# A change to a kernel

A Trainium2 kernel in Tile. Each change is traced through the code before it is run; then its result is given, and at the end why.

## The inputs

From the reference program:

~~~python
D_MODEL = 1024
BATCH = 1
SEQ = 1024
DEPTH = 2
DEC_BATCH = 8
DEC_SEQ = 1
PAST_LEN = 512
PAGE_SIZE = 128
N_MIXERS = 2
N_A_LAYERS = (DEPTH + 1) // 2
N_B_LAYERS = DEPTH // 2
CHUNK = 128
D_SGU = D_MODEL
SGU_GROUPS = 8
SGU_GROUP_DIM = D_SGU // SGU_GROUPS
N_HEADS = 8
HEAD_DIM = D_MODEL // N_HEADS
N_KV_HEADS = 2
KV_GROUP = N_HEADS // N_KV_HEADS
N_IDX_HEADS = 8
IDX_DIM = 64
TOPK_MAX = 256
Q_BLOCK = 128
Q_COLS = N_HEADS * HEAD_DIM
KV_COLS = N_KV_HEADS * HEAD_DIM
QI_COLS = N_IDX_HEADS * IDX_DIM
PROJ_B = Q_COLS + 2 * KV_COLS + QI_COLS + IDX_DIM + N_IDX_HEADS
D_FF = 2816
CONV_W = 3
ALPHA = (2 * DEPTH) ** 0.25
BETA = (8 * DEPTH) ** -0.25
LN_EPS = 1e-5
N_MOD = 6
kernel_name = 'hybrid_sgu_dsa_convglu_step'
~~~

The reference program's inputs, by name, type and shape:

~~~text
x_prompt: float32 [1, 1024, 1024]
x_sample: float32 [8, 1, 1024]
cache_k: float32 [1, 40, 128, 2, 128]
cache_v: float32 [1, 40, 128, 2, 128]
cache_kidx: float32 [1, 40, 128, 64]
state_conv: float32 [2, 8, 2, 2816]
page_table: int32 [8, 4]
c_prompt: float32 [1, 1024]
c_sample: float32 [8, 1024]
w_ada: float32 [2, 1024, 6144]
b_ada: float32 [2, 6144]
ln_g: float32 [2, 2, 1024]
ln_b: float32 [2, 2, 1024]
sgu_w_in: float32 [1, 1024, 2048]
sgu_b_in: float32 [1, 2048]
sgu_norm_g: float32 [1, 1024]
sgu_norm_b: float32 [1, 1024]
sgu_w_s: float32 [1, 8, 128, 128]
sgu_b_s: float32 [1, 8, 128]
sgu_w_out: float32 [1, 1024, 1024]
dsa_w_in: float32 [1, 1024, 2120]
dsa_w_out: float32 [1, 1024, 1024]
ffn_w_up: float32 [2, 1024, 5632]
ffn_conv_w: float32 [2, 3, 2816]
ffn_conv_b: float32 [2, 2816]
ffn_w_down: float32 [2, 2816, 1024]
~~~

## The kernel

This version passes the check below. Parts that the changes do not touch are left out, as marked.

~~~python
from collections import deque
from contextlib import ExitStack
import concourse.bass as bass
import concourse.tile as tile
from concourse import mybir
from concourse._compat import with_exitstack
F32 = mybir.dt.float32
F32R = mybir.dt.float32r
I32 = mybir.dt.int32
BF = mybir.dt.bfloat16
AF = mybir.ActivationFunctionType
OP = mybir.AluOpType
AX = mybir.AxisListType
D = 1024
KT = 8
NPT = 1024
NB = 8
T = NPT + NB
F = 2816
FT = 22
ALPHA = 4.0 ** 0.25
EPS = 1e-5
CH = [(0, 384), (384, 384), (768, 264)]
NEG = -1.0e30
BIG = 3.0e38
SCALE = 128 ** -0.5
KEEP_P = 256
KEEP_S = 128
NS = 513
SLOT = 1032
# ... lines 31 to 37 left out
):
    nc = tc.nc
    V, A, G, PE, SP = nc.vector, nc.scalar, nc.gpsimd, nc.tensor, nc.sync
    big = ctx.enter_context(tc.tile_pool(name="big", bufs=1))
    rpool = ctx.enter_context(tc.tile_pool(name="rp", bufs=1))
    tp = ctx.enter_context(tc.tile_pool(name="tp", bufs=1))
    wp = ctx.enter_context(tc.tile_pool(name="wp", bufs=4))
    raws = ctx.enter_context(tc.tile_pool(name="raws", bufs=3))
    sm = ctx.enter_context(tc.tile_pool(name="sm", bufs=1))
    dram = ctx.enter_context(tc.tile_pool(name="dram", bufs=1, space=bass.MemoryType.DRAM))
    psum = ctx.enter_context(tc.tile_pool(name="psum", bufs=4, space=bass.MemoryType.PSUM))
    if MANUAL:
        ctx.enter_context(tc.manual_schedule())
    BUFS = {"T": 13, "P": 2, "E": 2}
    def Tt(name, dt=F32, tag="T", n=SLOT):
        return tp.tile([128, n], dt, name=name, tag=tag, bufs=BUFS[tag])
    def bank(tag="A"):
        return psum.tile([128, 512], F32, name="ps" + tag, tag="ps" + tag)
    def mm(out, l, r, start, stop):
        PE.matmul(out, l, r, start=start, stop=stop)
    def mm3(out, w, x, first, last):
        mm(out, w[0], x[0], first, False)
        mm(out, w[0], x[1], False, False)
        mm(out, w[1], x[0], False, last)
    def mm3m(out, w, x, first, last):
        mm(out, w[0], x[0], first, False)
        mm(out, w[1], x[0], False, False)
        mm(out, w[0], x[1], False, last)
    def f(ap):
        return ap.bitcast(F32)
    def split(hi, lo, src, e_hi, e_lo):
        if e_hi == "A":
            A.activation(hi, src, AF.Copy)
        elif e_hi == "G":
            G.tensor_scalar(hi, src, 1.0, 0.0, op0=OP.mult, op1=OP.add)
        else:
            V.tensor_copy(hi, src)
        (V if e_lo == "V" else G).tensor_tensor(lo, src, f(hi), op=OP.subtract)
    def load_w(src, cols, pool=None, eng="GG"):
        n = KT * cols
        raw = raws.tile([128, SLOT], F32, name="raw", tag="raw")
        SP.dma_start(raw[:, :n].rearrange("p (k c) -> p k c", k=KT), src.rearrange("(k p) c -> p k c", p=128))
        if pool:
            hi, lo = Tt("whi", F32R, pool), Tt("wlo", F32R, pool)
        else:
            hi = wp.tile([128, SLOT], F32R, name="whi", tag="W")
            lo = wp.tile([128, SLOT], F32R, name="wlo", tag="W")
        split(hi[:, :n], lo[:, :n], raw[:, :n], eng[0], eng[1])
        return (hi[:, :n].rearrange("p (k c) -> p k c", k=KT), lo[:, :n].rearrange("p (k c) -> p k c", k=KT))
    def load_rows(src, pool=None, eng="GG"):
        raw = raws.tile([128, SLOT], F32, name="raw", tag="raw")
        SP.dma_start(raw[:, :1024], src)
        if pool:
            hi, lo = Tt("whi", F32R, pool), Tt("wlo", F32R, pool)
        else:
            hi = wp.tile([128, SLOT], F32R, name="whi", tag="W")
            lo = wp.tile([128, SLOT], F32R, name="wlo", tag="W")
        split(hi[:, :1024], lo[:, :1024], raw[:, :1024], eng[0], eng[1])
        return hi, lo
    Hh = big.tile([128, KT, T], F32R, name="Hh")
    Hl = big.tile([128, KT, T], F32R, name="Hl")
    fq = deque()
    def pump(n=1):
        for _ in range(n):
            if fq:
                fq.popleft()()
    def drain():
        while fq:
            fq.popleft()()
    def dense(w, cols, c, tag="A"):
        c0, n = CH[c]
        b = bank(tag)
        for k in range(KT):
            mm3(b[:cols, :n], (w[0][:, k, :cols], w[1][:, k, :cols]), (Hh[:, k, c0:c0 + n], Hl[:, k, c0:c0 + n]),
                k == 0, k == KT - 1)
        return b
    def blocks_of(c):
        return [[0, 1, 2], [3, 4, 5], [6, 7, 8]][c]
    def ntok(j):
        return 128 if j < 8 else 8
    ident = sm.tile([128, 128], F32, name="ident")
    V.memset(ident, 1.0)
    G.affine_select(out=ident, in_=ident, pattern=[[-1, 128]], compare_op=OP.is_equal, fill=0.0, base=0,
                    channel_multiplier=1)
    mhalf = sm.tile([128, 1], F32, name="mhalf")
    V.memset(mhalf, -0.5)
    def tr(out, in_):
        PE.transpose(out, in_, ident[:in_.shape[0], :in_.shape[0]])
# ... lines 126 to 129 left out
    SCT = sm.tile([128, KT, 32], F32, name="SCT", tag="x1")
# ... lines 131 to 135 left out
    MOD = [sm.tile([128, 48, 9], F32, name=f"MOD{l}") for l in range(2)]
# ... lines 137 to 143 left out
    PROW = Tt("prow", tag="E")
# ... lines 145 to 153 left out
    NPAR = r
    pLNG, pLNB, pBADA, pSBI, pSNG, pSNB, pCW, pCB = starts
    PAR = sm.tile([128, NPAR], F32, name="PAR")
# ... lines 157 to 161 left out
    def ada_round(L, r, mk):
        st = {}
        def step(k):
            if k == 0:
                st["b"] = bank("B")
            rw = [mk(), mk()]
            for half in range(2):
                SP.dma_start(rw[half][:, :1024],
                             w_ada[L, k * 128:(k + 1) * 128, 2048 * r + 1024 * half:2048 * r + 1024 * half + 1024])
            for g in range(4):
                PE.matmul(st["b"][32 * g:32 * g + 32, :512], SCT[:, k, :], rw[g // 2][:, (g % 2) * 512:(g % 2 + 1) * 512],
                          start=(k == 0), stop=(k == KT - 1), skip_group_check=True)
        def fin():
            S = mk()
            A.activation(S[:, :512], st["b"], AF.Copy)
            b2 = bank("B")
            for j in range(4):
                tr(b2[:, j * 128:(j + 1) * 128], S[:, j * 128:(j + 1) * 128])
            bb = PAR[:, pBADA + L * 48 + 16 * r:pBADA + L * 48 + 16 * r + 16].rearrange("p (g j) -> p g j", j=4)
            mo = MOD[L][:, 16 * r:16 * r + 16, :].rearrange("p (g j) c -> p g j c", j=4)
            src = b2.rearrange("p (j g c) -> p g j c", j=4, g=4)
            for g in range(4):
                V.tensor_tensor(mo[:, g], src[:, g, :, 0:9], bb[:, g].unsqueeze(2).to_broadcast([128, 4, 9]), op=OP.add)
# ... lines 185 to 187 left out
    def rawmk():
        return raws.tile([128, SLOT], F32, name="raw", tag="raw")
    XT = {}
    def newR(name, dt=F32):
        return [rpool.tile([128, KT, CH[c][1]], dt, name=f"{name}{c}", tag=f"R{c}") for c in range(3)]
    R = newR("R")
# ... lines 194 to 209 left out
    def zload(i):
        if i < 16:
            m = zorder[i]
            pieces[i] = load_w(win[:, m * 128:(m + 1) * 128], 128)
        elif i < 24:
            dt = i - 16
            pieces[i] = load_w(sgu_w_out[0][:, dt * 128:(dt + 1) * 128], 128, pool=[None, None, "T", "T", "T", "T", "T", "T"][dt])
# ... lines 217 to 223 left out
    def mod(L, i):
        return MOD[L][:, 8 * i:8 * i + 8, :]
    def gates(L, i, name):
        gp = sm.tile([128, KT], F32, name=name, tag="gp")
        gs = sm.tile([128, KT, NB], F32, name=name + "s", tag="gs")
        V.tensor_scalar(gp, mod(L, i)[:, :, 0], 1.0, None, op0=OP.add)
        V.tensor_scalar(gs, mod(L, i)[:, :, 1:9], 1.0, None, op0=OP.add)
        return gp, gs
    def affine(L, i, lnix):
        Gp = sm.tile([128, KT], F32, name="Gp", tag="Gp")
        Bp = sm.tile([128, KT], F32, name="Bp", tag="Bp")
        Gs = sm.tile([128, KT, NB], F32, name="Gs", tag="Gs")
        Bs = sm.tile([128, KT, NB], F32, name="Bs", tag="Bs")
        ga = sm.tile([128, KT], F32, name="ga", tag="ga")
        ba = sm.tile([128, KT], F32, name="ba", tag="ba")
# ... lines 239 to 255 left out
    def apply(c, k, b, af, R, lo="G"):
        Gp, Bp, Gs, Bs, ga, ba = af
        c0, n = CH[c]
        ht = sm.tile([128, 384], F32, name="ht", tag="ht", bufs=2)
        npr = min(n, NPT - c0)
        V.tensor_scalar(ht[:, :npr], b[:, :npr], Gp[:, k:k + 1], Bp[:, k:k + 1], op0=OP.mult, op1=OP.add)
        if n > npr:
            V.tensor_tensor(ht[:, npr:n], b[:, npr:n], Gs[:, k, :], op=OP.mult)
            V.tensor_tensor(ht[:, npr:n], ht[:, npr:n], Bs[:, k, :], op=OP.add)
        if R is not None:
            A.activation(R[c][:, k, :], b[:, :n], AF.Identity, scale=ga[:, k:k + 1], bias=ba[:, k:k + 1])
        split(Hh[:, k, c0:c0 + n], Hl[:, k, c0:c0 + n], ht[:, :n], "A", lo)
    def rstd_of(b0, b1, n):
        st = sm.tile([128, 2, 6], F32, name="st", tag="st", bufs=2)
        mv = sm.tile([128, 4], F32, name="mv", tag="mv", bufs=2)
        V.bn_stats(st[:n, 0, :], b0[:n, :512])
        V.bn_stats(st[:n, 1, :], b1[:n, :512])
        V.bn_aggr(mv[:n, 0:2], st[:n].rearrange("p a b -> p (a b)"))
        G.tensor_scalar(mv[:n, 1:2], mv[:n, 1:2], 1.0, EPS, op0=OP.mult, op1=OP.add)
        G.tensor_tensor(mv[:n, 2:3], mv[:n, 1:2], mhalf[:n], op=OP.pow)
        G.tensor_scalar(mv[:n, 3:4], mv[:n, 0:1], mv[:n, 2:3], -1.0, op0=OP.mult, op1=OP.mult)
        return mv[:n, 2:3], mv[:n, 3:4]
    def norm_block(src, j, nt, tag="B"):
        n = ntok(j)
        bb = [bank(tag), bank(tag)]
        for k in range(KT):
            tr(bb[k // 4][:n, (k % 4) * 128:(k % 4 + 1) * 128], src(k))
        rs, nm = rstd_of(bb[0], bb[1], n)
        for i in range(2):
            A.activation(nt[:n, i * 512:(i + 1) * 512], bb[i][:n, :512], AF.Identity, scale=rs, bias=nm)
    def rblock(R, j):
        o = j * 128 - CH[j // 3][0]
        return lambda k: R[j // 3][:, k, o:o + ntok(j)]
    def ln_steps(R, c, af, after=None, tag="B"):
        st = {}
        def t1(j):
            st[j] = rawmk() if j % 3 == 2 else Tt("n", tag="EP"[j % 3])
            norm_block(rblock(R, j), j, st[j], tag)
        def t2(k):
            b = bank(tag)
            for i, j in enumerate(blocks_of(c)):
                tr(b[:, i * 128:i * 128 + ntok(j)], st[j][:ntok(j), k * 128:(k + 1) * 128])
            apply(c, k, b, af, R)
# ... lines 299 to 306 left out
    PSC = [sm.tile([128, FT, NB], F32, name=f"PSC{l}") for l in range(2)]
# ... lines 308 to 319 left out
        def cw(j):
            return PAR[:, pCW + (l * 3 + j) * FT:pCW + (l * 3 + j + 1) * FT].unsqueeze(2).to_broadcast([128, FT, NB])
# ... lines 322 to 324 left out
        V.tensor_tensor(PSC[l], PSC[l], t2, op=OP.add)
# ... lines 326 to 329 left out
    C = Tt("C")
    wst = wsT[:, :1024].rearrange("p (g t) -> p g t", g=8)
    Cv = C[:, :1024].rearrange("p (g t) -> p g t", g=8)
    D8 = sm.tile([8, 8, 8], F32, name="D8")
    def sgu_consts():
        ws = Tt("ws")
        SP.dma_start(ws[:, :1024].rearrange("p (g s) -> p g s", g=8), sgu_w_s[0].rearrange("g t s -> t g s"))
        G.affine_select(out=ws[:, :1024].rearrange("p (g s) -> p g s", g=8), in_=ws[:, :1024].rearrange("p (g s) -> p g s", g=8),
                        pattern=[[0, 8], [-1, 128]], compare_op=OP.is_ge, fill=0.0, base=0, channel_multiplier=1)
# ... lines 339 to 344 left out
        ones = sm.tile([128, 128], F32, name="ones", tag="ht", bufs=2)
# ... lines 346 to 352 left out
        w00 = sm.tile([8, 8], F32, name="w00")
# ... lines 354 to 361 left out
    VT = [Tt(f"V{m}") for m in range(8)]
# ... lines 363 to 372 left out
    def mix(j, nt):
        n = ntok(j)
        for i in range(2):
            b = bank("B")
            for g in range(4):
                rhs = wst[:, 4 * i + g, :] if j < 8 else D8[:, 4 * i + g, :]
                mm(b[:, g * 128:g * 128 + n], nt[:n, (4 * i + g) * 128:(4 * i + g + 1) * 128], rhs, True, True)
            for g in range(4):
                m = 4 * i + g
                cc = Cv[:, m, :] if j < 8 else Cv[:, m, 0:1].to_broadcast([128, 8])
                V.scalar_tensor_tensor(VT[m][:, j * 128:j * 128 + n], b[:, g * 128:g * 128 + n],
                                       PAR[:, pSNG + m:pSNG + m + 1], cc, op0=OP.mult, op1=OP.add)
    NT = {}
    def vnorm(j):
        NT[j] = Tt("n", tag="E")
        norm_block(lambda k: VT[k][:, j * 128:j * 128 + ntok(j)], j, NT[j])
    def vmix(j):
        if j == 8:
            g0, g1 = rawmk(), rawmk()
            SP.dma_start(g0[:8, :D], bass.AP(tensor=sgu_norm_g.tensor, offset=sgu_norm_g.offset, ap=[[0, 8], [1, 1024]]))
            SP.dma_start(g1[:8, :D], bass.AP(tensor=sgu_norm_b.tensor, offset=sgu_norm_b.offset, ap=[[0, 8], [1, 1024]]))
            G.tensor_tensor(g0[:8, :D], NT[j][:8, :1024], g0[:8, :D], op=OP.mult)
            G.tensor_tensor(g0[:8, :D], g0[:8, :D], g1[:8, :D], op=OP.add)
            SP.dma_start(o_sgu[0, :, 0, :], g0[:8, :D])
        mix(j, NT[j])
# ... lines 398 to 400 left out
        fq.append(lambda j=j: (vnorm(j + 1) if j < 8 else None, vmix(j)))
    U = {}
    def product(m, c):
        c0, n = CH[c]
        V.tensor_tensor(VT[m][:, c0:c0 + n], VT[m][:, c0:c0 + n], U[m][:, c0:c0 + n], op=OP.mult)
# ... lines 406 to 429 left out
    def accumulate(R, dt, c, b, gate):
        gp, gs = gate
        c0, n = CH[c]
        npr = min(n, NPT - c0)
        V.scalar_tensor_tensor(R[c][:, dt, :npr], b[:, :npr], gp[:, dt:dt + 1], R[c][:, dt, :npr], op0=OP.mult, op1=OP.add)
        if n > npr:
            t8 = sm.tile([128, 8], F32, name="t8", tag="t8", bufs=2)
            V.tensor_tensor(t8, b[:, npr:n], gs[:, dt, :], op=OP.mult)
            V.tensor_tensor(R[c][:, dt, npr:n], R[c][:, dt, npr:n], t8, op=OP.add)
    def out_proj(pcs, R, gate, af, after=None):
        for c in range(3):
            for dt in range(8):
                b = dense(pcs[dt], 128, c)
                accumulate(R, dt, c, b, gate)
                pump(2)
            fq.extend(ln_steps(R, c, af))
    af = affine(0, 3, 0)
    out_proj([pieces[16 + d] for d in range(8)], R, gate, af)
    def conv_glu(l, R, gate, tail_af, last, slow, prefetch=None):
        up = ffn_w_up[l]
        wl = {}
        def wload(i):
            ff, s = divmod(i, 3)
            if ff >= FT:
                return
            if s < 2:
                wl[ff, s] = load_w(up[:, s * F + ff * 128:s * F + (ff + 1) * 128], 128)
            else:
                wl[ff, s] = load_rows(ffn_w_down[l, ff * 128:(ff + 1) * 128, :], pool="T")
        alast = sm.tile([128, 10, FT], F32, name="alast", tag="x2")
        gg = {}
        dq = deque()
        def down(grp, c, dt):
            c0, n = CH[c]
            b = bank("B")
            for i, ff in enumerate(grp):
                w = wl[ff, 2]
                mm3(b[:, :n], [x[:, dt * 128:(dt + 1) * 128] for x in w], [x[:, c0:c0 + n] for x in gg[ff]],
                    i == 0, i == len(grp) - 1)
            accumulate(R, dt, c, b, gate)
        def dpump(n):
            for _ in range(n):
                if dq:
                    dq.popleft()()
        tick = [0]
        def background():
            pump(2)
            tick[0] += 1
            if slow and not fq and tick[0] % 4 == 0:
                slow.popleft()()
        for i in range(3):
            wload(i)
        for ff in range(FT):
# ... lines 483 to 487 left out
            def gate_part(c):
# ... lines 489 to 491 left out
                A.activation(As[:, c0:c0 + n], b[:, :n], AF.Copy)
                A.activation(Cc[:, c0:c0 + npr], b[:, :npr], AF.Identity, scale=w2, bias=cb)
                if n > npr:
                    V.scalar_tensor_tensor(Cc[:, NPT:T], b[:, npr:n], w2, PSC[l][:, ff, :], op0=OP.mult, op1=OP.add)
# ... lines 496 to 500 left out
            def up_part(c):
                c0, n = CH[c]
                b = dense(wl[ff, 1], 128, c)
                V.tensor_tensor(Cc[:, c0:c0 + n], b[:, :n], Cc[:, c0:c0 + n], op=OP.mult)
                split(gh[:, c0:c0 + n], gl[:, c0:c0 + n], Cc[:, c0:c0 + n], "A", "V")
# ... lines 506 to 517 left out
            if ff < FT - 3:
                dq.extend(lambda c=c, dt=dt, ff=ff: down([ff], c, dt) for c in range(3) for dt in range(8))
        dpump(100)
        drain()
        while slow:
            slow.popleft()()
        if prefetch:
            prefetch()
        for c in range(3):
# ... lines 527 to 529 left out
            if tail_af:
                fq.extend(ln_steps(R, c, tail_af, (lambda c=c: last(c)) if last else None, "A"))
            else:
                last(c)
# ... lines 534 to 546 left out
    xsp = [dram.tile([128, KT, CH[c][1]], F32, name=f"xsp{c}") for c in range(3)]
    af_box = {}
    def spill(c):
        SP.dma_start(xsp[c], R[c])
    class Lazy:
        def __iter__(self):
            if "v" not in af_box:
                af_box["v"] = affine(1, 0, 1)
            return iter(af_box["v"])
    dwin = dsa_w_in[0]
    dcols = [(2048, 72)] + [(1536 + 128 * i, 128) for i in range(4)] + [(1024 + 128 * i, 128) for i in range(4)] \
        + [(128 * i, 128) for i in range(8)]
    pcs = {}
    def dload(i):
        if i < len(dcols):
            o, n = dcols[i]
            pcs[i] = load_w(dwin[:, o:o + n], n, "T" if 2 <= i < 5 else None)
        elif i < len(dcols) + 8:
            dt = i - len(dcols)
            pcs[i] = load_w(dsa_w_out[0][:, dt * 128:(dt + 1) * 128], 128, pool=[None, None, "T", "T", "T", "T", "T", "T"][dt], eng="GG" if dt % 2 else "AV")
    conv_glu(0, R, gate, Lazy(), spill, slow, lambda: (dload(0), dload(1)))
    misc = Tt("misc")
    at = [0]
    def carve(n, p=128):
        v = misc[:p, at[0]:at[0] + n]
        at[0] += n
        return v
    cmin, m01, bits = carve(128), carve(256), carve(31).bitcast(I32)
    onec, rmask, rep, ET, PN = carve(1), carve(8), carve(128, 8), carve(128, 8), carve(128, 8)
    WI, OS8, WM = carve(64), carve(64), carve(8)
    QSI = sm.tile([64, 8, 32], F32, name="QSI", tag="x1")
    WI = WI.rearrange("p (b c) -> p b c", b=8)
    OS8 = OS8.rearrange("p (b c) -> p b c", b=8)
    V.memset(cmin, BIG)
    G.affine_select(out=cmin, in_=cmin, pattern=[[-1, 128]], compare_op=OP.is_ge, fill=-BIG, base=0, channel_multiplier=1)
    V.memset(m01[:, 0:128], 0.0)
    V.tensor_scalar(m01[:, 128:256], cmin, 0.0, NEG, op0=OP.is_lt, op1=OP.mult)
    V.memset(onec, 1.0)
    for i in range(31):
        V.memset(bits[:, i:i + 1], 1 << i)
    V.memset(rmask, 1.0)
    rv = rmask.rearrange("p (j e) -> p j e", e=2)
    G.affine_select(out=rv, in_=rv, pattern=[[-32, 4], [-8, 2]], compare_op=OP.is_ge, fill=0.0, base=0, channel_multiplier=1)
    G.affine_select(out=rv, in_=rv, pattern=[[32, 4], [8, 2]], compare_op=OP.is_ge, fill=0.0, base=7, channel_multiplier=-1)
    V.memset(rep, 0.0)
    rr = rep.rearrange("p (j e h) -> p j e h", e=4, h=8)
    V.memset(rr[:, :, 0:2, :], 1.0)
    for e in range(2):
        G.affine_select(out=rr[:, :, e, :], in_=rr[:, :, e, :], pattern=[[0, 4], [1, 8]], compare_op=OP.is_equal, fill=0.0, base=0,
                        channel_multiplier=-1)
    b = bank("B")
    tr(b[:8, 0:128], rmask)
    V.tensor_copy(ET, b[:8, 0:128])
    junk = Tt("junk", BF, n=2 * SLOT)
    junkV, junkA = junk[:, 0:1024], junk[:, 1024:2048]
    pidx = sm.tile([128, 8], I32, name="pidx")
    iop = sm.tile([128, 1], F32, name="iop")
# ... lines 604 to 607 left out
    V.tensor_scalar(pidx, pidx, 32.0, iop, op0=OP.mult, op1=OP.add)
# ... lines 609 to 611 left out
    def gather(dst, src, s):
        G.indirect_dma_start(out=dst, out_offset=None, in_=src,
                             in_offset=bass.IndirectOffsetOnAxis(ap=pidx[:, s:s + 1], axis=0))
    KW = Tt("KW")
    KIh, KIl = Tt("KIh", F32R), Tt("KIl", F32R)
    def ki_part(c):
        b = dense(pcs[0], 72, c, "B")
        c0, n = CH[c]
        npr = min(n, NPT - c0)
        A.activation(KIh[0:64, c0:c0 + npr], b[0:64, :npr], AF.Copy)
        V.tensor_copy(KIh[64:128, c0:c0 + npr], b[0:64, :npr])
        V.tensor_tensor(KIl[0:64, c0:c0 + npr], b[0:64, :npr], f(KIh[0:64, c0:c0 + npr]), op=OP.subtract)
        G.tensor_scalar(KIl[64:128, c0:c0 + npr], f(KIl[0:64, c0:c0 + npr]), 1.0, 0.0, op0=OP.mult, op1=OP.add)
        A.activation(KW[0:72, c0:c0 + n], b[0:72, :n], AF.Copy)
    kiT = sm.tile([64, 8], F32, name="kiT")
    kis = sm.tile([8, 64], F32, name="kis")
    wisT = sm.tile([8, 8], F32, name="wisT")
# ... lines 629 to 643 left out
    QI = newR("QI", F32R)
    V.memset(QSI, 0.0)
    def qi_part(t, c):
        b = dense(pcs[1 + t], 128, c, "B")
        c0, n = CH[c]
        npr = min(n, NPT - c0)
        h0, h1 = 2 * t, 2 * t + 1
        A.activation(QI[c][0:64, h0, :npr], b[0:64, :npr], AF.Copy)
        A.activation(QI[c][64:128, h1, :npr], b[64:128, :npr], AF.Copy)
        V.tensor_tensor(QI[c][64:128, h0, :npr], b[0:64, :npr], f(QI[c][0:64, h0, :npr]), op=OP.subtract)
        V.tensor_tensor(QI[c][0:64, h1, :npr], b[64:128, :npr], f(QI[c][64:128, h1, :npr]), op=OP.subtract)
        if n > npr:
            for e in range(2):
# ... lines 657 to 669 left out
    dload(6)
    fq.append(ki_rows)
    Spk = {7: (Tt("S7"), 0), 6: (Tt("S6"), 0), 5: (Tt("S5"), 0)}
    s24 = Tt("S24")
    Spk[2], Spk[4] = (s24, 0), (s24, 384)
    Spk[3] = (Tt("S3"), 0)
    def S(b):
        t, o = Spk[b]
        return t[:, o:o + 128 * (b + 1)]
    def segs(w):
        return [(s, min(512, w - s)) for s in range(0, w, 512)]
    def idx_steps(b):
        def step(h, s, n):
            p = bank("B")
            q = QI[b // 3][:, h, (b % 3) * 128:(b % 3 + 1) * 128]
            mm(p[:, :n], q, KIh[:, s:s + n], True, False)
            mm(p[:, :n], q, KIl[:, s:s + n], False, True)
            rl = raws.tile([128, SLOT], F32, name="raw", tag="raw")
            A.activation(rl[:, :n], p[:, :n], AF.Relu, scale=0.125)
            if h == 0:
                V.tensor_scalar(S(b)[:, s:s + n], rl[:, :n], WI[:, b, h:h + 1], None, op0=OP.mult)
            else:
                V.scalar_tensor_tensor(S(b)[:, s:s + n], rl[:, :n], WI[:, b, h:h + 1], S(b)[:, s:s + n], op0=OP.mult, op1=OP.add)
        def diag():
            V.tensor_tensor(S(b)[:, b * 128:], S(b)[:, b * 128:], cmin, op=OP.min)
        return [lambda h=h, s=s, n=n: step(h, s, n) for h in range(8) for s, n in segs(128 * (b + 1))] + [diag]
    def search(name, x, n, W, K, eng):
        box = sm.tile([128, 8], F32, name="box" + name)[:n]
        cnt, acc, s = box[:, 0:1], box[:, 1:2], box[:, 2:3]
        t, cand, bs, ng = (box[:, i:i + 1].bitcast(I32) for i in range(3, 7))
        if eng == "V":
            def count(c):
                V.tensor_scalar(junkV[:n, :W], x, c, 0.0, op0=OP.is_ge, op1=OP.add, accum_out=cnt)
            yield count(0.0)
            V.tensor_scalar(s, cnt, K - 0.5, 2.0, op0=OP.is_ge, op1=OP.mult)
            V.tensor_scalar(s, s, -1.0, None, op0=OP.add)
            V.tensor_scalar(ng, cnt, K - 0.5, None, op0=OP.is_lt)
            V.tensor_scalar(t, cnt, K - 0.5, -2147483648.0, op0=OP.is_lt, op1=OP.mult)
            V.tensor_tensor(cand, t, bits[:n, 30:31], op=OP.bitwise_or)
            for i in range(30, -1, -1):
                yield count(f(cand))
                V.tensor_scalar(acc, cnt, -(K - 0.5), s, op0=OP.add, op1=OP.mult)
                V.tensor_scalar(bs, acc, 0.0, float(1 << i), op0=OP.is_gt, op1=OP.mult)
                V.tensor_tensor(t, t, bs, op=OP.bitwise_or)
                if i:
                    V.tensor_tensor(cand, t, bits[:n, i - 1:i], op=OP.bitwise_or)
            V.tensor_tensor(t, t, ng, op=OP.add)
        else:
            def count(c):
                A.activation(junkA[:n, :W], x, AF.Sign, bias=c, scale=-1.0, accum_out=cnt)
            lim = W - 2 * K + 0.5
            yield count(0.0)
            G.tensor_scalar(s, cnt, lim, 2.0, op0=OP.is_lt, op1=OP.mult)
            G.tensor_scalar(s, s, 1.0, -1.0, op0=OP.mult, op1=OP.add)
            G.tensor_scalar(ng, cnt, lim, 1.0, op0=OP.is_gt, op1=OP.mult)
            G.tensor_scalar(t, cnt, lim, -2147483648.0, op0=OP.is_gt, op1=OP.mult)
            G.tensor_tensor(cand, t, bits[:n, 30:31], op=OP.add)
            for i in range(30, -1, -1):
                yield count(f(cand))
                G.tensor_scalar(acc, cnt, -lim, s, op0=OP.add, op1=OP.mult)
                G.tensor_scalar(bs, acc, 0.0, float(1 << i), op0=OP.is_lt, op1=OP.mult)
                G.tensor_tensor(t, t, bs, op=OP.add)
                if i:
                    G.tensor_tensor(cand, t, bits[:n, i - 1:i], op=OP.add)
            G.tensor_tensor(t, t, ng, op=OP.add)
            while lock:
                yield
            lock.append(1)
            cum = Tt("cum", tag="E")
            yield V.tensor_scalar(cum[:n, :W], x, f(t), 0.0, op0=OP.is_gt, op1=OP.add, accum_out=cnt)
            V.tensor_scalar(bs, cnt, K - 0.5, s, op0=OP.is_ge, op1=OP.mult)
            V.tensor_tensor(t, t, bs, op=OP.add)
        if eng == "V":
            while lock:
                yield
            lock.append(1)
            cum = Tt("cum", tag="E")
        yield V.tensor_scalar(cum[:n, :W], x, f(t), 0.0, op0=OP.is_gt, op1=OP.add, accum_out=cnt)
        V.tensor_scalar(acc, cnt, -1.0, float(K), op0=OP.mult, op1=OP.add)
        eq = Tt("eq", tag="E")
        yield V.tensor_scalar(eq[:n, :W], x, f(t), None, op0=OP.is_equal)
        yield V.tensor_tensor_scan(cum[:n, :W], onec[:n].to_broadcast([n, W]), eq[:n, :W], 0.0, op0=OP.mult, op1=OP.add)
        yield V.scalar_tensor_tensor(eq[:n, :W], cum[:n, :W], acc, eq[:n, :W], op0=OP.is_gt, op1=OP.mult)
        yield V.scalar_tensor_tensor(x, x, f(t), eq[:n, :W], op0=OP.is_lt, op1=OP.add)
        yield G.tensor_scalar(x, x, NEG, 0.0, op0=OP.mult, op1=OP.add)
        lock.pop()
    sq = {"V": deque(), "A": deque()}
    done, lock = set(), []
    def spin(nv, na):
        for e, n, width in (("V", nv, 1), ("A", na, 2)):
            for _ in range(n):
                for key, g in list(sq[e])[:width]:
                    if next(g, "end") == "end":
                        sq[e].remove((key, g))
                        done.add(key)
    def ensure(key):
        while key not in done:
            spin(1, 1)
    def sample_scores():
        kc = [Tt("kc"), Tt("kc")]
        st = {}
        def load(h):
            for s in range(4 * h, 4 * h + 4):
                gather(kc[h][:, (s % 4) * 256:(s % 4 + 1) * 256], cki, s)
        def pair(ss):
            if not st:
                st["p"] = bank("A")
            kt = Tt("kt")
            for i, s in enumerate(ss):
                b = bank("B")
                for r in range(4):
                    o = (s % 4) * 256 + r * 64
                    tr(b[0:64, r * 128:(r + 1) * 128], kc[s // 4][:, o:o + 64])
                A.activation(kt[0:64, i * 512:(i + 1) * 512].rearrange("d (p r) -> d r p", r=4),
                             b[0:64, :].rearrange("d (r p) -> d r p", r=4), AF.Copy)
            for i, s in enumerate(ss):
                r0, e = 32 * (s // 2), s % 2
                PE.matmul(st["p"][r0:r0 + 32, :512], QSI[:, s, :], kt[0:64, i * 512:(i + 1) * 512], start=(e == 0), stop=(e == 1),
                          skip_group_check=True)
        def end():
            rl = rawmk()
            A.activation(rl[:, :512], st["p"], AF.Relu, scale=0.125)
            pn = bank("B")
            for s in range(NB):
                r0, e = 32 * (s // 2), s % 2
                PE.matmul(pn[r0:r0 + 32, :8], QSI[:, s, :], kiT, start=(e == 0), stop=(e == 1), skip_group_check=True)
            A.activation(rl[:, 512:520], pn[:, :8], AF.Relu, scale=0.125)
            b = bank("B")
            mm(b[:, :8], rep, wisT, True, True)
            V.tensor_tensor(WM, b[:, :8], rmask, op=OP.mult)
            b, b2 = bank("B"), bank("B")
            mm(b[:8, :512], WM, rl[:, :512], True, True)
            mm(b2[:8, :8], WM, rl[:, 512:520], True, True)
            V.tensor_copy(SS[:8, :512], b[:8, :512])
            V.tensor_tensor(t88, b2[:8, :8], ident[0:8, 0:8], op=OP.mult)
            V.tensor_reduce(SS[:8, 512:513], t88, axis=AX.X, op=OP.add)
            V.memset(SS[:8, 513:514], 0.0)
            sq["V"].append(("s", search("s", SS[:8, :NS], 8, NS, KEEP_S, "V")))
        return [lambda: load(0), lambda: load(1)] + [lambda x=x: pair(x) for x in ((0, 2), (1, 3), (4, 6), (5, 7))] + [end]
    SS = Spk[3][0][:, 512:1026]
    t88 = sm.tile([8, 8], F32, name="t88")
    ENG = {2: "V", 3: "A", 4: "V", 5: "A", 6: "A", 7: "V"}
    for b in range(2, 8):
        fq.extend(idx_steps(b))
        fq.append(lambda b=b: sq[ENG[b]].append((b, search(f"p{b}", S(b), 128, 128 * (b + 1), KEEP_P, ENG[b]))))
        if b == 4:
            fq.extend(sample_scores())
    KTs = []
    VO = []
    knT = sm.tile([128, 2, 8], F32, name="knT")
    ksr, vsr = rawmk()[:8, :256], sm.tile([8, 256], F32, name="vsr", tag="x2")
    def kv_rows(kf, keep, srow, o_p, o_s):
        dst = []
        def go(i):
            if i % 2 == 0:
                dst.append(Tt("KO", tag="E") if keep is None else Tt("VO"))
                if keep is not None:
                    keep.append(dst[-1])
            b = bank("B")
            for j in range(2):
# ... lines 830 to 835 left out
        def end():
            b = bank("B")
            for h in range(2):
                tr(b[:8, h * 128:(h + 1) * 128], kf[h][:, NPT:T])
            V.tensor_copy(srow, b[:8, :256])
            SP.dma_start(o_s[0, :, 0].rearrange("b h d -> b (h d)"), srow)
        return [lambda i=i: go(i) for i in range(4)] + [end]
    for w in range(2):
        kf = [Tt("kf0", tag="P"), Tt("kf1", tag="P")]
        for kvh in range(2):
            i = 5 + 2 * w + kvh
            if w == 0:
                kh, kl = Tt("kh", F32R), Tt("kl", F32R)
                KTs.append((kh, kl))
            for c in range(3):
                b = dense(pcs[i], 128, c)
                c0, n = CH[c]
                A.activation(kf[kvh][:, c0:c0 + n], b[:, :n], AF.Copy)
                if w == 0:
                    G.tensor_scalar(kh[:, c0:c0 + n], kf[kvh][:, c0:c0 + n], 1.0, 0.0, op0=OP.mult, op1=OP.add)
                    G.tensor_tensor(kl[:, c0:c0 + n], kf[kvh][:, c0:c0 + n], f(kh[:, c0:c0 + n]), op=OP.subtract)
                    if c == 2:
                        V.tensor_copy(knT[:, kvh, :], b[:, n - 8:n])
# ... lines 859 to 861 left out
        if w == 0:
            fq.extendleft(reversed(kv_rows(kf, None, ksr, o_kp, o_ks)))
        else:
            fq.extend(kv_rows(kf, VO, vsr, o_vp, o_vs))
    drain()
    Q = newR("Q")
    for h in range(8):
        for c in range(3):
            b = dense(pcs[9 + h], 128, c)
            c0, n = CH[c]
            A.activation(Q[c][:, h, :], b[:, :n], AF.Copy)
# ... lines 873 to 875 left out
    def mask(b):
        return m01[:, 128:256] if b == 0 else (m01 if b == 1 else S(b))
    def qk_head(b, h):
        W = 128 * (b + 1)
# ... lines 880 to 886 left out
        L = wp.tile([128, SLOT], F32, name="L", tag="W")
        Lt[b, h] = L
        mx = sm.tile([128, 4], F32, name="mx", tag="mx", bufs=8)
        sg = segs(W)
        for s, (o, n) in enumerate(sg):
            p = bank("A")
            mm3m(p[:, :n], (qv[0][:, h, :], qv[1][:, h, :]), (KTs[g][0][:, o:o + n], KTs[g][1][:, o:o + n]), True, True)
            V.tensor_tensor_reduce(L[:, o:o + n], p[:, :n], mask(b)[:, o:o + n], 1.0, -BIG if s == 0 else mx[:, 0:1],
                                   op0=OP.add, op1=OP.max, accum_out=mx[:, s:s + 1])
        V.tensor_scalar(mx[:, 2:3], mx[:, len(sg) - 1:len(sg)], -SCALE, None, op0=OP.mult)
        A.activation(L[:, :W], L[:, :W], AF.Exp, bias=mx[:, 2:3], scale=SCALE, accum_out=mx[:, 3:4])
        V.reciprocal(mx[:, 3:4], mx[:, 3:4])
        G.tensor_scalar(L[:, :W], L[:, :W], mx[:, 3:4], 0.0, op0=OP.mult, op1=OP.add)
    def pv_head(b, h):
# ... lines 901 to 904 left out
        for k0 in range(0, b + 1, 4):
            kn = min(4, b + 1 - k0)
            p = bank("B")
            for kt in range(kn):
                tr(p[:, kt * 128:(kt + 1) * 128], Lt[b, h][:, (k0 + kt) * 128:(k0 + kt + 1) * 128])
            ph = rawmk()
            A.activation(ph[:, :kn * 128], p[:, :kn * 128], AF.Copy)
            for kt in range(kn):
                k = k0 + kt
                v = VO[k // 4][:, (k % 4) * 256 + g * 128:(k % 4) * 256 + (g + 1) * 128]
                mm(o[:, i * 128:(i + 1) * 128], v, ph[:, kt * 128:(kt + 1) * 128], k == 0, k == b)
        if i == 3:
            dh, dl = (x[:, 4 * g:4 * g + 4, b * 128:(b + 1) * 128] for x in (Hh, Hl))
            ov = o.rearrange("p (h t) -> p h t", h=4)
            A.activation(dh, ov, AF.Copy)
            V.tensor_tensor(dl, ov, f(dh), op=OP.subtract)
    def sample_attention():
        samp = rpool.tile([128, 3 * SLOT], F32, name="samp", tag="R0")
# ... lines 923 to 929 left out
        L = samp[:, 512:1025]
        KT2 = [samp[:, SLOT * i:SLOT * i + 1024] for i in (1, 2)]
        ms = sm.tile([128, 4], F32, name="ms")
        t8 = sm.tile([128, 8], F32, name="t8b")
        def keys(s):
            kc = Tt("kc", tag="E")
            gather(kc[:, :1024], ck, s)
            kt = st["kt", s] = KT2[s // 2 % 2]
            for v in range(2):
                b = bank("B")
                for r in range(4):
                    tr(b[:, r * 128:(r + 1) * 128], kc[:, r * 256 + v * 128:r * 256 + (v + 1) * 128])
                A.activation(kt[:, v * 512:(v + 1) * 512].rearrange("d (p r) -> d r p", r=4),
                             b.rearrange("d (r p) -> d r p", r=4), AF.Copy)
        def scores(ss):
            if "p" not in st:
                st["p"] = bank("A")
            for v in range(2):
                for s in ss:
                    r0, first = 32 * (s // 2), s % 2 == 0 and v == 0
                    PE.matmul(st["p"][r0:r0 + 32, :512], qsa[:, s, v, :], st["kt", s][:, v * 512:(v + 1) * 512], start=first, stop=False,
                              skip_group_check=True)
        def softmax():
# ... lines 953 to 973 left out
        def transposed():
            b = bank("B")
            for r in range(4):
                tr(b[:, r * 128:(r + 1) * 128], L[:, r:512:4])
            st["PT"] = KT2[0]
            A.activation(st["PT"][:, :512], b, AF.Copy)
            V.tensor_scalar(t8, rmask, L[:, 512:513], None, op0=OP.mult)
            b = bank("B")
            tr(b[:8, :128], t8)
            V.tensor_copy(PN, b[:8, :128])
# ... lines 984 to 990 left out
            def od(s):
                r0 = 32 * (s % 4)
                return st["o"][r0:r0 + 32, (s // 4) * 256:(s // 4 + 1) * 256]
# ... lines 994 to 999 left out
        def end():
            OS = KT2[1]
            V.tensor_copy(OS[:, :512], st["o"])
            b = bank("B")
            for i in range(4):
                tr(b[:, i * 128:(i + 1) * 128], OS[:, i * 128:(i + 1) * 128])
            for i in range(4):
                bh, v = divmod(i, 2)
                for e in range(2):
                    src = b[:, i * 128:(i + 1) * 128].rearrange("p (j r) -> p j r", j=4)[:, e::2, 8 * e + 4 * v:8 * e + 4 * v + 4]
                    V.tensor_copy(OS8[:, 4 * v:4 * v + 4, 4 * bh + e:4 * bh + e + 3:2], src.rearrange("p j g -> p g j"))
            split(Hh[:, :, NPT:T], Hl[:, :, NPT:T], OS8, "A", "V")
# ... lines 1012 to 1018 left out
    LAG = 2
    R1 = {}
    def reload(c):
        R1[c] = rpool.tile([128, KT, CH[c][1]], F32, name=f"R1{c}", tag=f"R{c}")
        SP.dma_start(R1[c], xsp[c])
# ... lines 1024 to 1040 left out
    R = [R1[c] for c in range(3)]
# ... lines 1042 to 1048 left out
    def final(c):
        if c == 0:
            for i, src in enumerate((ln_g, ln_b)):
                gbt[i] = raws.tile([128, SLOT], F32, name="raw", tag="raw")
                SP.dma_start(gbt[i][:, :D], bass.AP(tensor=src.tensor, offset=src.offset + 3 * D, ap=[[0, 128], [1, D]]))
        def go(j):
            n = ntok(j)
            y = Tt("y")
            norm_block(rblock(R, j), j, y, "A")
            V.tensor_tensor(y[:n, :D], y[:n, :D], gbt[0][:n, :D], op=OP.mult)
            V.tensor_tensor(y[:n, :D], y[:n, :D], gbt[1][:n, :D], op=OP.add)
            if j < 8:
                SP.dma_start(y_prompt[0, j * 128:(j + 1) * 128, :], y[:, :D])
            else:
                SP.dma_start(y_sample[:, 0, :], y[:8, :D])
# ... lines 1064 to 1067 left out
MANUAL = False
_INS = ['x_prompt', 'x_sample', 'cache_k', 'cache_v', 'cache_kidx', 'state_conv', 'page_table', 'c_prompt', 'c_sample',
        'w_ada', 'b_ada', 'ln_g', 'ln_b', 'sgu_w_in', 'sgu_b_in', 'sgu_norm_g', 'sgu_norm_b', 'sgu_w_s', 'sgu_b_s', 'sgu_w_out',
        'dsa_w_in', 'dsa_w_out', 'ffn_w_up', 'ffn_conv_w', 'ffn_conv_b', 'ffn_w_down']
_OUTS = [(1, 1024, 1024), (8, 1, 1024), (1, 1, 1024, 2, 128), (1, 1, 1024, 2, 128), (1, 1, 1024, 64), (1, 8, 1, 2, 128),
         (1, 8, 1, 2, 128), (1, 8, 1, 64), (1, 8, 1, 1024), (2, 1, 2, 2816), (2, 8, 2, 2816)]
def kernel(**inputs):
# ... lines 1075 to 1080 left out
    for name in _INS:
        a = _np.ascontiguousarray(inputs[name])
        arrays[f"in_{name}_dram"] = a
        args.append(nc.dram_tensor(f"in_{name}_dram", a.shape, mybir.dt.from_np(a.dtype), kind="ExternalInput").ap())
    for i, shape in enumerate(_OUTS):
        args.append(nc.dram_tensor(f"out_{i}_dram", shape, F32, kind="ExternalOutput").ap())
# ... lines 1087 to 1091 left out
~~~

## The check

Each version is built for the chip and then run in the instruction-level simulator with its race detector on. The run must end, and the outputs must be finite and agree with the reference within bounds. A version can fail by a data race, a semaphore race, a deadlock, NaN or inf, wrong values, a read of memory that it has not written, or a refusal by the build. The simulator fills memory that was never written with NaN and refuses most reads of bytes that still belong to an earlier tile. Tile gives a tile its slot at its first write; tiles of one tag take their slots in the order in which the code first writes them, while other ready work may be reordered; a deadlock over slots is found when the kernel is built.

## Change 1, to the kernel above

~~~diff
--- before.py
+++ after.py
@@ -560,7 +560,7 @@
     def dload(i):
         if i < len(dcols):
             o, n = dcols[i]
-            pcs[i] = load_w(dwin[:, o:o + n], n, "T" if 2 <= i < 5 else None)
+            pcs[i] = load_w(dwin[:, o:o + n], n, "T" if 2 <= i < 5 else None, eng="GV" if i >= 9 else "GG")
         elif i < len(dcols) + 8:
             dt = i - len(dcols)
             pcs[i] = load_w(dsa_w_out[0][:, dt * 128:(dt + 1) * 128], 128, pool=[None, None, "T", "T", "T", "T", "T", "T"][dt], eng="GG" if dt % 2 else "AV")
@@ -693,75 +693,92 @@
         def diag():
             V.tensor_tensor(S(b)[:, b * 128:], S(b)[:, b * 128:], cmin, op=OP.min)
         return [lambda h=h, s=s, n=n: step(h, s, n) for h in range(8) for s, n in segs(128 * (b + 1))] + [diag]
-    def search(name, x, n, W, K, eng):
-        box = sm.tile([128, 8], F32, name="box" + name)[:n]
-        cnt, acc, s = box[:, 0:1], box[:, 1:2], box[:, 2:3]
-        t, cand, bs, ng = (box[:, i:i + 1].bitcast(I32) for i in range(3, 7))
+    def search(name, items, eng):
+        m = len(items)
+        box = sm.tile([128, 8, m], F32, name="box" + name)
+        cnt, acc, s, lim, sg = (box[:, i, :] for i in range(5))
+        t, cand, bs = (box[:, i, :].bitcast(I32) for i in range(5, 8))
+        ng = sm.tile([128, m], I32, name="ng" + name)
+        def bit(i):
+            return bits[:, i:i + 1].to_broadcast([128, m])
         if eng == "V":
-            def count(c):
-                V.tensor_scalar(junkV[:n, :W], x, c, 0.0, op0=OP.is_ge, op1=OP.add, accum_out=cnt)
-            yield count(0.0)
-            V.tensor_scalar(s, cnt, K - 0.5, 2.0, op0=OP.is_ge, op1=OP.mult)
+            def counts(c):
+                for i, (_, x, n, W, K) in enumerate(items):
+                    V.tensor_scalar(junkV[:n, :W], x, c if c == 0.0 else f(c[:n, i:i + 1]), 0.0, op0=OP.is_ge, op1=OP.add,
+                                    accum_out=cnt[:n, i:i + 1])
+            V.memset(box, 0.0)
+            for i, it in enumerate(items):
+                V.memset(lim[:, i:i + 1], it[4] - 0.5)
+            yield counts(0.0)
+            V.tensor_tensor(acc, cnt, lim, op=OP.subtract)
+            V.tensor_scalar(s, acc, 0.0, 2.0, op0=OP.is_ge, op1=OP.mult)
             V.tensor_scalar(s, s, -1.0, None, op0=OP.add)
-            V.tensor_scalar(ng, cnt, K - 0.5, None, op0=OP.is_lt)
-            V.tensor_scalar(t, cnt, K - 0.5, -2147483648.0, op0=OP.is_lt, op1=OP.mult)
-            V.tensor_tensor(cand, t, bits[:n, 30:31], op=OP.bitwise_or)
+            V.tensor_scalar(ng, acc, 0.0, None, op0=OP.is_lt)
+            V.tensor_scalar(t, acc, 0.0, -2147483648.0, op0=OP.is_lt, op1=OP.mult)
+            V.tensor_tensor(cand, t, bit(30), op=OP.bitwise_or)
             for i in range(30, -1, -1):
-                yield count(f(cand))
-                V.tensor_scalar(acc, cnt, -(K - 0.5), s, op0=OP.add, op1=OP.mult)
+                yield counts(cand)
+                V.tensor_tensor(acc, cnt, lim, op=OP.subtract)
+                V.tensor_tensor(acc, acc, s, op=OP.mult)
                 V.tensor_scalar(bs, acc, 0.0, float(1 << i), op0=OP.is_gt, op1=OP.mult)
                 V.tensor_tensor(t, t, bs, op=OP.bitwise_or)
                 if i:
-                    V.tensor_tensor(cand, t, bits[:n, i - 1:i], op=OP.bitwise_or)
+                    V.tensor_tensor(cand, t, bit(i - 1), op=OP.bitwise_or)
             V.tensor_tensor(t, t, ng, op=OP.add)
         else:
-            def count(c):
-                A.activation(junkA[:n, :W], x, AF.Sign, bias=c, scale=-1.0, accum_out=cnt)
-            lim = W - 2 * K + 0.5
-            yield count(0.0)
-            G.tensor_scalar(s, cnt, lim, 2.0, op0=OP.is_lt, op1=OP.mult)
+            def counts(c, scale):
+                for i, (_, x, n, W, K) in enumerate(items):
+                    A.activation(junkA[:n, :W], x, AF.Sign, bias=c if c == 0.0 else f(c[:, i:i + 1]),
+                                 scale=scale if scale == -1.0 else scale[:, i:i + 1], accum_out=cnt[:, i:i + 1])
+            for i, it in enumerate(items):
+                G.memset(lim[:, i:i + 1], it[3] - 2 * it[4] + 0.5)
+            yield counts(0.0, -1.0)
+            G.tensor_tensor(acc, cnt, lim, op=OP.subtract)
+            G.tensor_scalar(s, acc, 0.0, 2.0, op0=OP.is_lt, op1=OP.mult)
             G.tensor_scalar(s, s, 1.0, -1.0, op0=OP.mult, op1=OP.add)
-            G.tensor_scalar(ng, cnt, lim, 1.0, op0=OP.is_gt, op1=OP.mult)
-            G.tensor_scalar(t, cnt, lim, -2147483648.0, op0=OP.is_gt, op1=OP.mult)
-            G.tensor_tensor(cand, t, bits[:n, 30:31], op=OP.add)
+            G.tensor_tensor(lim, lim, s, op=OP.mult)
+            G.tensor_scalar(ng, acc, 0.0, 1.0, op0=OP.is_gt, op1=OP.mult)
+            G.tensor_scalar(bs, acc, 0.0, -2147483648.0, op0=OP.is_gt, op1=OP.mult)
+            G.tensor_tensor(ng, ng, bs, op=OP.add)
+            G.tensor_scalar(sg, s, -1.0, 0.0, op0=OP.mult, op1=OP.add)
+            G.memset(t, 0)
+            G.tensor_tensor(cand, t, bit(30), op=OP.add)
             for i in range(30, -1, -1):
-                yield count(f(cand))
-                G.tensor_scalar(acc, cnt, -lim, s, op0=OP.add, op1=OP.mult)
+                yield counts(cand, sg)
+                G.tensor_tensor(acc, cnt, lim, op=OP.subtract)
                 G.tensor_scalar(bs, acc, 0.0, float(1 << i), op0=OP.is_lt, op1=OP.mult)
                 G.tensor_tensor(t, t, bs, op=OP.add)
                 if i:
-                    G.tensor_tensor(cand, t, bits[:n, i - 1:i], op=OP.add)
+                    G.tensor_tensor(cand, t, bit(i - 1), op=OP.add)
             G.tensor_tensor(t, t, ng, op=OP.add)
+        for i, (key, x, n, W, K) in enumerate(items):
+            ci, ai, si, bi, ti = (v[:n, i:i + 1] for v in (cnt, acc, s, bs, t))
             while lock:
                 yield
             lock.append(1)
             cum = Tt("cum", tag="E")
-            yield V.tensor_scalar(cum[:n, :W], x, f(t), 0.0, op0=OP.is_gt, op1=OP.add, accum_out=cnt)
-            V.tensor_scalar(bs, cnt, K - 0.5, s, op0=OP.is_ge, op1=OP.mult)
-            V.tensor_tensor(t, t, bs, op=OP.add)
-        if eng == "V":
-            while lock:
-                yield
-            lock.append(1)
-            cum = Tt("cum", tag="E")
-        yield V.tensor_scalar(cum[:n, :W], x, f(t), 0.0, op0=OP.is_gt, op1=OP.add, accum_out=cnt)
-        V.tensor_scalar(acc, cnt, -1.0, float(K), op0=OP.mult, op1=OP.add)
-        eq = Tt("eq", tag="E")
-        yield V.tensor_scalar(eq[:n, :W], x, f(t), None, op0=OP.is_equal)
-        yield V.tensor_tensor_scan(cum[:n, :W], onec[:n].to_broadcast([n, W]), eq[:n, :W], 0.0, op0=OP.mult, op1=OP.add)
-        yield V.scalar_tensor_tensor(eq[:n, :W], cum[:n, :W], acc, eq[:n, :W], op0=OP.is_gt, op1=OP.mult)
-        yield V.scalar_tensor_tensor(x, x, f(t), eq[:n, :W], op0=OP.is_lt, op1=OP.add)
-        yield G.tensor_scalar(x, x, NEG, 0.0, op0=OP.mult, op1=OP.add)
-        lock.pop()
+            if eng == "A":
+                yield V.tensor_scalar(cum[:n, :W], x, f(ti), 0.0, op0=OP.is_gt, op1=OP.add, accum_out=ci)
+                V.tensor_scalar(bi, ci, K - 0.5, si, op0=OP.is_ge, op1=OP.mult)
+                V.tensor_tensor(ti, ti, bi, op=OP.add)
+            yield V.tensor_scalar(cum[:n, :W], x, f(ti), 0.0, op0=OP.is_gt, op1=OP.add, accum_out=ci)
+            V.tensor_scalar(ai, ci, -1.0, float(K), op0=OP.mult, op1=OP.add)
+            eq = Tt("eq", tag="E")
+            yield V.tensor_scalar(eq[:n, :W], x, f(ti), None, op0=OP.is_equal)
+            yield V.tensor_tensor_scan(cum[:n, :W], onec[:n].to_broadcast([n, W]), eq[:n, :W], 0.0, op0=OP.mult, op1=OP.add)
+            yield V.scalar_tensor_tensor(eq[:n, :W], cum[:n, :W], ai, eq[:n, :W], op0=OP.is_gt, op1=OP.mult)
+            yield V.scalar_tensor_tensor(x, x, f(ti), eq[:n, :W], op0=OP.is_lt, op1=OP.add)
+            G.tensor_scalar(x, x, NEG, 0.0, op0=OP.mult, op1=OP.add)
+            lock.pop()
+            done.add(key)
     sq = {"V": deque(), "A": deque()}
     done, lock = set(), []
     def spin(nv, na):
         for e, n, width in (("V", nv, 1), ("A", na, 2)):
             for _ in range(n):
-                for key, g in list(sq[e])[:width]:
+                for g in list(sq[e])[:width]:
                     if next(g, "end") == "end":
-                        sq[e].remove((key, g))
-                        done.add(key)
+                        sq[e].remove(g)
     def ensure(key):
         while key not in done:
             spin(1, 1)
@@ -804,16 +821,23 @@
             V.tensor_tensor(t88, b2[:8, :8], ident[0:8, 0:8], op=OP.mult)
             V.tensor_reduce(SS[:8, 512:513], t88, axis=AX.X, op=OP.add)
             V.memset(SS[:8, 513:514], 0.0)
-            sq["V"].append(("s", search("s", SS[:8, :NS], 8, NS, KEEP_S, "V")))
+            pend["s"] = ("s", SS[:8, :NS], 8, NS, KEEP_S)
         return [lambda: load(0), lambda: load(1)] + [lambda x=x: pair(x) for x in ((0, 2), (1, 3), (4, 6), (5, 7))] + [end]
     SS = Spk[3][0][:, 512:1026]
     t88 = sm.tile([8, 8], F32, name="t88")
-    ENG = {2: "V", 3: "A", 4: "V", 5: "A", 6: "A", 7: "V"}
-    for b in range(2, 8):
+    pend = {b: (b, S(b), 128, 128 * (b + 1), KEEP_P) for b in range(2, 8)}
+    def start_search(name, eng, keys):
+        sq[eng].append(search(name, [pend[k] for k in keys], eng))
+    for b in (2, 3, 5, 6, 4, 7):
         fq.extend(idx_steps(b))
-        fq.append(lambda b=b: sq[ENG[b]].append((b, search(f"p{b}", S(b), 128, 128 * (b + 1), KEEP_P, ENG[b]))))
-        if b == 4:
+        if b == 2:
+            fq.append(lambda: start_search("V1", "V", (2,)))
+        elif b == 6:
+            fq.append(lambda: start_search("A1", "A", (3, 5, 6)))
+        elif b == 4:
             fq.extend(sample_scores())
+        elif b == 7:
+            fq.append(lambda: start_search("V2", "V", (4, 7, "s")))
     KTs = []
     VO = []
     knT = sm.tile([128, 2, 8], F32, name="knT")
~~~

### Trace

1. The diff, hunk by hunk.
 - `dload`: for `i >= 9` the split uses "GV", so `lo` is subtracted on Vector. Tags stay as they were.
 - `search`: takes a list of items. `box` is [128, 8, m], `ng` is a new tile, and the counts sit in columns. The A path keeps a magnitude in `t` and uses a per-row `scale`. The tail loops over items under `lock` and does `done.add(key)`.
 - `spin`: the deque holds bare generators.
 - `sample_scores.end`: fills `pend["s"]` instead of starting a search.
 - Issue loop: order (2, 3, 5, 6, 4, 7), searches V1=(2), A1=(3,5,6), V2=(4,7,"s"). `sample_scores` still follows b=4. This moves the first writes of S5 and S6, tag "T", 13 slots.

2. `eng="GV"`: `split` picks `V if e_lo == "V"`, which subtracts `f(hi)` from the raw tile in SBUF. This is legal on Vector and closes.

3. V path, values. `V.memset(box, 0.0)` writes every column, so partitions 8 to 127 of the "s" column hold 0 before `acc = cnt - lim` reads them. `lim` becomes 255.5, 255.5, 127.5. With s=+1, `acc*s > 0` is the old test, and with s=-1 it is the same product as before. Unused rows run to t=-1, plus ng=1, and are never read because the tail slices `[:n]`. First trip: cand = t | bit 30. Last trip i=0 skips cand. This closes.

4. A path, values. Here `box` has no memset; is a column read before it is written? `lim` is written by `G.memset` and `cnt[:, i]` by each activation over n=128. `acc`, `s`, `ng`, `bs`, `sg`, `t` and `cand` are each written at full width before use. Sign algebra: for s=+1, sg=-1 gives sign(c-x), as before. For s=-1, sg=+1 gives sign(x+|c|), the negative of the old term, so the old `(cnt-lim)*(-1)` equals cnt' + lim. The new `lim*s` is -lim, so cnt' - (-lim) is the same. At the end `ng` = 1 - 2^31 is added to the magnitude, giving the old pattern. The Trainium skill states that a GPSIMD add with all operands of one 32-bit integer dtype is exact and wrapping, so the low bits survive. The result equals the old one.

5. Operands: `scale` and `bias` are [128,1] fp32 SBUF columns, which an ACTIVATE takes. `bit(i)` is a step-0 broadcast source. Both are legal.

6. Python control flow: can `ensure(key)` spin for ever? The printed `drain()` runs before `Q`, so all three `start_search` calls are made by then. `pend["s"]` is filled by `end`, queued ahead of idx 7 and V2. Each item pops `lock`, so waiters move on. This closes.

7. Tag "E" (2 slots): `cum` and `eq` under one lock, with KO tiles between. A KO is released after its copies and its store, which do not depend on `eq`. This closes on the printed lines.

8. Tag "T", 13 slots: does the moved order still fit? First writes now run S24 (b=2), S3, S5, S6, then b=4 into S24, then `kc`, `kc`, `kt`, then S7. Before, they ran S24, S3, then b=4, then `kc`, `kc`, `kt`, and only afterwards S5, S6, S7.
 Tiles that stay live when `load(0)` runs:
 - `misc` (bits, rmask, WI, onec): 1
 - - `junk` (written by V1's counts, and as scratch by every later search): 1
 - `KIh`, `KIl` (idx 7 still reads them): 2
 - S24, S3, S5, S6 (read later by the searches and as masks): 4
 
 That is 8. The main loop at w=0 also writes `kh`, `kl` for both `kvh`: 4 tiles kept in `KTs` until attention, making 12. `KW` and the qi weights are taken as already released.

9. Which comes first, `kc` or the second `kh`? Entries ahead of `load(0)`: b=2 gives 8+1 steps plus a start = 10; b=3 gives 9; b=5 gives 17; b=6 gives 17 plus a start = 18; b=4 gives 17. The sum is 71, plus `ki_rows` if it is still queued. The second `kh` is first written at c=0 of kvh=1, after three earlier `dense` calls. The pump count per `dense` is in lines left out. To put `kc` first it would need about 24 entries per `dense`, while the whole queue is about 96 entries over 12 `dense` calls, roughly 8 each, and `drain()` takes the rest. So `kc` very likely follows all four `kh`/`kl` tiles.

10. Following it with 12 live: `kc[0]` takes slot 13. `kc[1]`, next in tag order, needs a 14th. `kt` of `pair((0,2))` comes after `kc[1]`. What frees a slot? `kc[0]` is released only after the transposes of `pair((0,2))` and `pair((1,3))`. Those fill "B" banks, which `A.activation` empties into `kt`; there are 4 such banks. The first pair needs 2 banks and the second 2 more, so the four transposes of `kc[0]` could all fit in 4 banks.

11. Correction to the closing of step 10: could `kc[0]` then be released without `kt`? Pair (0,2) uses s=0,2 and pair (1,3) uses s=1,3, hence exactly 4 banks of "psB" if no other "B" user lies between. Idx steps and `kv_rows` share the tag, but they are issued before or after and release their banks. So `kc[0]` might be freed if the transposes run ahead, and `kc[1]` takes its slot. Then `kt` for pair (0,2) needs a slot: 12 + `kc[1]` = 13. `kc[1]` is released only after the transposes of (4,6) and (5,7), which need banks 5 to 8. Those banks wait for activations into `kt`. No slot, no bank: the cycle holds either way.

12. Can anything else free a slot? `KIh`/`KIl` wait for idx 7, whose S7 is first written after `kt` in the tag. S3, S5 and S6 wait for masks in `qk_head`. `junk` waits for V2, which needs S7. None can move. In the old order the same moment held 6 + 4 = 10, and `kc`, `kc`, `kt` made exactly 13, so it fitted.

13. Weighing: the values agree and the operands are legal. The fault is the slot cycle on "T", with 15 tiles wanted in 13 slots, found while building. What remains open is the unseen pump rate of step 9. The forecast is a deadlock over slots.

Verdict before the run: it deadlocks (chance of passing: 24 in 100).

### Result

The version deadlocked.

~~~text
DeadlockException: Deadlock detected!
Tile g15_17830 (needed by I-17832, InstTensorScalarPtr from kernel.py::229) is waiting for a slot of tag 'gp' of pool 'sm' (bufs=1); all of that tag's slots are held by g12_16892.
Tile g15s_17831 (needed by I-17833, InstTensorScalarPtr from kernel.py::230) is waiting for a slot of tag 'gs' of pool 'sm' (bufs=1); all of that tag's slots are held by g12s_16893.
Tile kt_13114 (needed by I-13120, InstActivation from kernel.py::800) is waiting for a slot of tag 'T' of pool 'tp' (bufs=13); all of that tag's slots are held by KIh_11621, KIl_11622, S24_12269, S3_12270, S5_12268, S6_12267, junk_11608, kc_12273, kh_12279, kh_12527, kl_12280, kl_12528, misc_11558.
Tile psB_13184 (needed by I-13185, InstMatmult from kernel.py::125) is waiting for a slot of tag 'psB' (without tag= or offset=, a tile's tag is its name) of pool 'psum' (bufs=4); all of that tag's slots are held by psB_13115, psB_13121, psB_13169, psB_13175.
If the tiles on a line above must be live at the same time, raise bufs= for their tag or give some of them another tag.
  line 1111, in kernel: with _tile.TileContext(nc, schedule_with_timeline_sim=True) as tc:
~~~

## Trying a fix

Steps 8 to 12 found it: `kt_13114` waits on tag 'T', whose 13 slots hold step 8's eight, four `kh`/`kl` and `kc_12273`. The repair must put `S5` and `S6` behind `kt`. Reordering the issue loop does so; the batches V1, A1, V2 stay.

~~~diff
--- before.py
+++ after.py
@@ -829,5 +829,5 @@
     def start_search(name, eng, keys):
         sq[eng].append(search(name, [pend[k] for k in keys], eng))
-    for b in (2, 3, 5, 6, 4, 7):
+    for b in range(2, 8):
         fq.extend(idx_steps(b))
         if b == 2:
~~~

Six tiles plus four `kh`/`kl` leave three slots, exactly `kc`, `kc`, `kt`; afterwards `S5`, `S6`, `S7` take them. A1 still starts after b=6, and `pend["s"]` is filled before V2. The margin is zero, as in the passing kernel. The new risks are the later searches meeting left-out attention lines, the three `ng` tiles' space in `sm`, and operand rules that the deadlock hid. A pass is the likelier outcome. Chance of passing: 77 in 100.

The patched version passed the check.

The run confirms that the old block order cures the fault: `S5` and `S6` no longer hold slots while `kt` waits for one; the patched version was not run on a chip. "exactly `kc`, `kc`, `kt`" counts all four `kh`/`kl` first, a guess at the left-out pump rate, and "The margin is zero" rests on the same guess. "must put `S5` and `S6` behind `kt`" is too strict: the build was one slot short, so one of the two might have been enough, and the message also offers a larger `bufs=` or another tag. A1 gives up its start before b=4. Queueing `sample_scores()` after b=3 in the changed loop is another place, untested.

## Why change 1 failed

The rule comes from the stated check: tiles of one tag are first written in code order. Other ready work may still run ahead, but a tile that is freed only after a first write waiting behind `kt` cannot make room for it. Before the change, `sample_scores` was queued ahead of b=5, so the two sample caches and `kt` took their slots first and gave them back to the later score tiles.

On a chip. The build stops while the instructions are being ordered, so no program exists and nothing reaches a chip.

The trace in hindsight. The trace's forecast was right, by the true cause. Steps 8 to 12 decided it; step 11, that `kc[0]` may be freed and "the cycle holds either way", matches the message, with one kc and four psB banks held. Step 10's "needs a 14th" for `kc[1]` was corrected there; its "four transposes of `kc[0]`" are sixteen `tr` calls, four to each of the four banks. Step 13's "15 tiles wanted in 13 slots" is false: with `kc[0]` gone, 13 are held and `kt` is the fourteenth.

Step 9 guessed the pump rate from left-out lines. The result does not give the rate, but it bears out the order that mattered, since both kh and both kl are among the holders while `kt` waits. Its sum of 71 entries recounts correctly (10+9+17+18+17). Step 8's guess that `KW` and the qi weights were released is also settled: neither is listed.

Step 12's old-order count of ten rests on the same unseen rate, and there fewer entries stand ahead of `load(0)`. The old order passed, and so did the patched version, which restores it, but neither run shows a slot count. The pass also bears out steps 3 to 5 on the values and operands of the batched search.

To carry over. When a change reorders queued work that shares a slot tag, list the tiles still live at each new first write, and check that those freed only by work that must wait for that write, directly or through a later tile, together with the tile being written, fit in the tag's slots.
